# Early expert picks in the even portions, kept in a spare score slot, with a matching guard on the score copies and re-spaced convolution taps

A Trainium2 kernel in raw Bass, reviewed for correctness before it was run.

## The reference

~~~python
import math
import jax, jax.numpy as jnp
from jax import lax
import numpy as np
D_MODEL = 1024
BATCH = 1
SEQ = 256
DEPTH = 2
DEC_BATCH = 8
DEC_SEQ = 4
PAST_LEN = 2048
PAGE_SIZE = 128
CHUNK = 128
A_GROUPS = 8
A_GROUP_DIM = 128
D_A = A_GROUPS * A_GROUP_DIM
D_B = D_MODEL
CONV_W = 31
N_MEM = 256
M_HEADS = 4
M_HEAD_DIM = 256
D_M = M_HEADS * M_HEAD_DIM
PEER_HEADS = 8
PEER_KEY_DIM = 128
PEER_HALF = PEER_KEY_DIM // 2
N_KEYS = 128
N_EXPERTS = N_KEYS * N_KEYS
PEER_TOPK = 16
PEER_BLOCK = 256
EPS = 1e-6
SPLITS = [D_A, 2 * D_A, 2 * D_A + D_B, 2 * D_A + 2 * D_B, 2 * D_A + 2 * D_B + D_M,
          2 * D_A + 2 * D_B + D_M + D_MODEL, 2 * D_A + 2 * D_B + D_M + 2 * D_MODEL]
D_IN = 2 * D_A + 2 * D_B + D_M + 3 * D_MODEL
kernel_name = 'hybrid_sgu_conformer_peer_decoder_step'
def _rmsnorm(x, g):
    xf = x.astype(jnp.float32)
    y = xf * lax.rsqrt(jnp.mean(xf * xf, axis=-1, keepdims=True) + EPS)
    return (y * g.astype(jnp.float32)).astype(x.dtype)
def _layernorm(x, g, b):
    xf = x.astype(jnp.float32)
    mu = jnp.mean(xf, axis=-1, keepdims=True)
    var = jnp.mean(jnp.square(xf - mu), axis=-1, keepdims=True)
    y = (xf - mu) * lax.rsqrt(var + EPS)
    return (y * g.astype(jnp.float32) + b.astype(jnp.float32)).astype(x.dtype)
def _spatial_gate(u, v, ws, bs, ln_g, ln_b):
    n, t, _ = u.shape
    L = min(t, CHUNK)
    nc = t // L
    vn = _layernorm(v, ln_g, ln_b)
    vc = vn.reshape(n, nc, L, A_GROUPS, A_GROUP_DIM)
    w = jnp.tril(ws[:, :L, :L])
    s = jnp.einsum('gts,ncsgd->nctgd', w, vc) + bs[:, :L].T[None, None, :, :, None]
    return u * s.reshape(n, t, D_A), vn
def _causal_depthwise(x_ext, w, b):
    y = lax.conv_general_dilated(x_ext, w[:, None, :], (1,), 'VALID',
                                 dimension_numbers=('NWC', 'WIO', 'NWC'),
                                 feature_group_count=x_ext.shape[-1])
    return y + b
def _mem_attend(q, mk, mv):
    n, t, _ = q.shape
    qh = q.reshape(n, t, M_HEADS, M_HEAD_DIM)
    s = jnp.einsum('nthd,nmhd->nhtm', qh, mk).astype(jnp.float32) * (M_HEAD_DIM ** -0.5)
    p = jax.nn.softmax(s, axis=-1).astype(q.dtype)
    o = jnp.einsum('nhtm,nmhd->nthd', p, mv)
    return o.reshape(n, t, D_M)
def _mixing_sublayer(x, mem_k, mem_v, conv_past, w):
    xn = _rmsnorm(x, w['norm_mix_g'])
    h = xn @ w['w_in']
    u_a, v_a, val_b, gate_b, q_m, gl_a, gl_b, gl_m = jnp.split(h, SPLITS, axis=-1)
    y_a, vn = _spatial_gate(jax.nn.gelu(u_a, approximate=False), jax.nn.gelu(v_a, approximate=False),
                            w['a_ws'], w['a_bs'], w['a_ln_g'], w['a_ln_b'])
    glu = val_b * jax.nn.sigmoid(gate_b)
    ext = jnp.concatenate([conv_past, glu], axis=1)
    new_conv = ext[:, -(CONV_W - 1):]
    c = _causal_depthwise(ext, w['b_conv_w'], w['b_conv_b'])
    y_b = jax.nn.silu(_layernorm(c, w['b_ln_g'], w['b_ln_b']))
    y_m = _mem_attend(q_m, mem_k, mem_v)
    merged = (jax.nn.sigmoid(gl_a) * (y_a @ w['w_o_a'])
              + jax.nn.sigmoid(gl_b) * (y_b @ w['w_o_b'])
              + jax.nn.sigmoid(gl_m) * (y_m @ w['w_o_m']))
    return x + merged @ w['w_out'], vn, new_conv
def _peer(xn, wq, keys, u_tab, v_tab):
    n, t, d = xn.shape
    n_tok = n * t
    n_blk = -(-n_tok // PEER_BLOCK)
    pad = n_blk * PEER_BLOCK - n_tok
    xt = jnp.pad(xn.reshape(n_tok, d), ((0, pad), (0, 0))).reshape(n_blk, PEER_BLOCK, d)
    def block(xb):
        q = (xb @ wq).reshape(PEER_BLOCK, PEER_HEADS, 2, PEER_HALF)
        s = jnp.einsum('bhpk,hpnk->bhpn', q, keys)
        v1, i1 = lax.top_k(s[:, :, 0], PEER_TOPK)
        v2, i2 = lax.top_k(s[:, :, 1], PEER_TOPK)
        cand = (v1[..., :, None] + v2[..., None, :]).reshape(PEER_BLOCK, PEER_HEADS, PEER_TOPK * PEER_TOPK)
        cv, ci = lax.top_k(cand, PEER_TOPK)
        e1 = jnp.take_along_axis(i1, ci // PEER_TOPK, axis=-1)
        e2 = jnp.take_along_axis(i2, ci % PEER_TOPK, axis=-1)
        eid = e1 * N_KEYS + e2
        g = jax.nn.softmax(cv.astype(jnp.float32), axis=-1).astype(xb.dtype)
        hid = jax.nn.gelu(jnp.einsum('bd,bhkd->bhk', xb, u_tab[eid]), approximate=False)
        return jnp.einsum('bhk,bhkd->bd', g * hid, v_tab[eid])
    y = lax.map(block, xt)
    return y.reshape(n_blk * PEER_BLOCK, d)[:n_tok].reshape(n, t, d)
def setup_inputs(seed: int = 0) -> dict:
    key = jax.random.key(seed)
    ks = iter(jax.random.split(key, 40))
    f32 = jnp.float32
    def nrm(shape, scale):
        return jax.random.normal(next(ks), shape, f32) * scale
    def gain(shape):
        return 1.0 + 0.05 * jax.random.normal(next(ks), shape, f32)
    return {
        'x_prompt': nrm((BATCH, SEQ, D_MODEL), 1.0),
        'x_sample': nrm((DEC_BATCH, DEC_SEQ, D_MODEL), 1.0),
        'mem_prompt': nrm((BATCH, N_MEM, D_MODEL), 1.0),
        'cache_mem_k': nrm((DEPTH, DEC_BATCH, N_MEM, M_HEADS, M_HEAD_DIM), 1.0),
        'cache_mem_v': nrm((DEPTH, DEC_BATCH, N_MEM, M_HEADS, M_HEAD_DIM), 1.0),
        'state_conv': nrm((DEPTH, DEC_BATCH, CONV_W - 1, D_B), 0.5),
        'norm_mix_g': gain((DEPTH, D_MODEL)),
        'w_in': nrm((DEPTH, D_MODEL, D_IN), D_MODEL ** -0.5),
        'a_ln_g': gain((DEPTH, D_A)),
        'a_ln_b': nrm((DEPTH, D_A), 0.02),
        'a_ws': nrm((DEPTH, A_GROUPS, CHUNK, CHUNK), 0.5 * CHUNK ** -0.5),
        'a_bs': gain((DEPTH, A_GROUPS, CHUNK)),
        'b_conv_w': nrm((DEPTH, CONV_W, D_B), CONV_W ** -0.5),
        'b_conv_b': nrm((DEPTH, D_B), 0.02),
        'b_ln_g': gain((DEPTH, D_B)),
        'b_ln_b': nrm((DEPTH, D_B), 0.02),
        'mem_norm_g': gain((DEPTH, D_MODEL)),
        'w_mem_k': nrm((DEPTH, D_MODEL, D_M), D_MODEL ** -0.5),
        'w_mem_v': nrm((DEPTH, D_MODEL, D_M), D_MODEL ** -0.5),
        'w_o_a': nrm((DEPTH, D_A, D_MODEL), D_A ** -0.5),
        'w_o_b': nrm((DEPTH, D_B, D_MODEL), D_B ** -0.5),
        'w_o_m': nrm((DEPTH, D_M, D_MODEL), D_M ** -0.5),
        'w_out': nrm((DEPTH, D_MODEL, D_MODEL), 0.5 * D_MODEL ** -0.5),
        'norm_ffn_g': gain((DEPTH, D_MODEL)),
        'peer_wq': nrm((DEPTH, D_MODEL, PEER_HEADS * PEER_KEY_DIM), D_MODEL ** -0.5),
        'peer_keys': nrm((DEPTH, PEER_HEADS, 2, N_KEYS, PEER_HALF), PEER_HALF ** -0.5),
        'peer_u': nrm((DEPTH, N_EXPERTS, D_MODEL), D_MODEL ** -0.5),
        'peer_v': nrm((DEPTH, N_EXPERTS, D_MODEL), (PEER_HEADS * PEER_TOPK) ** -0.5),
        'final_norm_g': gain((D_MODEL,)),
    }
def reference(x_prompt, x_sample, mem_prompt, cache_mem_k, cache_mem_v, state_conv,
              norm_mix_g, w_in, a_ln_g, a_ln_b, a_ws, a_bs, b_conv_w, b_conv_b, b_ln_g, b_ln_b,
              mem_norm_g, w_mem_k, w_mem_v, w_o_a, w_o_b, w_o_m, w_out,
              norm_ffn_g, peer_wq, peer_keys, peer_u, peer_v, final_norm_g):
    xp, xs = x_prompt, x_sample
    n_p, n_mem = mem_prompt.shape[0], mem_prompt.shape[1]
    mk_p, mv_p, conv_p, conv_s, chunk_v_s = [], [], [], [], []
    for l in range(DEPTH):
        lw = {'norm_mix_g': norm_mix_g[l], 'w_in': w_in[l], 'a_ln_g': a_ln_g[l], 'a_ln_b': a_ln_b[l],
              'a_ws': a_ws[l], 'a_bs': a_bs[l], 'b_conv_w': b_conv_w[l], 'b_conv_b': b_conv_b[l],
              'b_ln_g': b_ln_g[l], 'b_ln_b': b_ln_b[l], 'w_o_a': w_o_a[l], 'w_o_b': w_o_b[l],
              'w_o_m': w_o_m[l], 'w_out': w_out[l]}
        mem_n = _rmsnorm(mem_prompt, mem_norm_g[l])
        kp = (mem_n @ w_mem_k[l]).reshape(n_p, n_mem, M_HEADS, M_HEAD_DIM)
        vp = (mem_n @ w_mem_v[l]).reshape(n_p, n_mem, M_HEADS, M_HEAD_DIM)
        zero_past = jnp.zeros((xp.shape[0], CONV_W - 1, D_B), xp.dtype)
        xp, _, cp = _mixing_sublayer(xp, kp, vp, zero_past, lw)
        xp = xp + _peer(_rmsnorm(xp, norm_ffn_g[l]), peer_wq[l], peer_keys[l], peer_u[l], peer_v[l])
        xs, vns, cs = _mixing_sublayer(xs, cache_mem_k[l], cache_mem_v[l], state_conv[l], lw)
        xs = xs + _peer(_rmsnorm(xs, norm_ffn_g[l]), peer_wq[l], peer_keys[l], peer_u[l], peer_v[l])
        mk_p.append(kp)
        mv_p.append(vp)
        conv_p.append(cp)
        conv_s.append(cs)
        chunk_v_s.append(vns)
    y_prompt = _rmsnorm(xp, final_norm_g)
    y_sample = _rmsnorm(xs, final_norm_g)
    new_mem_k_prompt = jnp.stack(mk_p)
    new_mem_v_prompt = jnp.stack(mv_p)
    new_conv_prompt = jnp.stack(conv_p)
    new_conv_sample = jnp.stack(conv_s)
    new_chunk_v_sample = jnp.stack(chunk_v_s)
    return (y_prompt, y_sample, new_mem_k_prompt, new_mem_v_prompt, new_conv_prompt, new_conv_sample, new_chunk_v_sample)
_drawn_inputs = setup_inputs
def setup_inputs(seed=0):
    import zlib
    import numpy as np
    out = dict(_drawn_inputs(seed))
    spreads = {}
    factors = {'a_ln_b': 2.787,
     'a_bs': 4.172,
     'b_conv_b': 4.812,
     'b_ln_g': 3.731,
     'b_ln_b': 8.0,
     'norm_ffn_g': 3.812}
    for name, (base, spread) in spreads.items():
        noise = np.random.default_rng([zlib.crc32(name.encode()), seed]).standard_normal(out[name].shape)
        drawn = base * np.exp(spread * noise) if base else spread * noise
        out[name] = __import__('jax').numpy.asarray(drawn.astype(out[name].dtype))
    for name, factor in factors.items():
        out[name] = (out[name] * factor).astype(out[name].dtype)
    return out
~~~

## The kernel before

This version passed the check below.

Parts that the change does not touch are left out, as marked.

~~~python
from contextlib import ExitStack
import numpy as np
import concourse.bass as bass
from concourse import mybir
F32 = mybir.dt.float32
U32 = mybir.dt.uint32
ALU = mybir.AluOpType
ACT = mybir.ActivationFunctionType
AX = mybir.AxisListType
P = 128
DEPTH = 2
D = 1024
KB = D // P
T_S = 32
NSEQ, DSEQ = 8, 4
TILES = 3
CONV_W = 31
PAST = CONV_W - 1
M = 256
HEADS, HD = 4, 256
EPS = 1e-6
PH, NK, TOPK = 8, 128, 16
NEXP = NK * NK
NEG = -3.0e38
PORTIONS = 2 * DEPTH
COLS = (P, P + T_S)
TB = ((0,), (1, 2))
NORMED = ((0,), (1,), (0,), (1, 2))
GROUPS = (4, 5)
STEPS = (8, 10)
FIRST = [sum(STEPS[i % 2] for i in range(m)) for m in range(PORTIONS + 1)]
NSTEP = FIRST[PORTIONS]
PAIRS = 8
SLOTS = 5
SCORE_SLOTS = 9
def slot(t):
    return t if t < 3 else (0, 3, 1, 2, 4)[(t - 3) % SLOTS]
def uses(t):
    return sum(slot(i) == slot(t) for i in range(t))
def holder(t):
    return next((i for i in range(t - 1, -1, -1) if slot(i) == slot(t)), None)
GROUP = []
for _m in range(PORTIONS):
    _t = [(2, P, 0)] if _m % 2 else []
    _t += [(_m % 2, 32 * _j, 32 * _j) for _j in range(4)]
    GROUP += [(_m,) + _g for _g in _t]
CACHED = (0, 3)
def items(m):
    if m % 2 == 0:
        kinds = [("glu", 0, 8), ("mk", 0, 1), ("q", 0, 1), ("mk", 1, 2), ("q", 1, 2), ("mk", 2, 3), ("q", 2, 3), ("mk", 3, 4),
                 ("mv", 0, 1), ("q", 3, 4), ("mv", 1, 4), ("va", 0, 4)]
    else:
        kinds = [("glu", 0, 8), ("q", 0, 4), ("va", 0, 3)]
        kinds += [("ck", 0, 8), ("va", 3, 4), ("cv", 0, 8)] if m in CACHED else [("va", 3, 4)]
    kinds += [("mg", 0, 8), ("ua", 0, 4), ("mg", 8, 24), ("out", 0, 4), ("wq", 0, 2), ("keys", 0, 1), ("wq", 2, 4)]
    return [(m, k, i) for k, a, b in kinds for i in range(a, b)]
EARLY = [(1, "glu", i) for i in range(4)]
KEPT = [("va", 3)]
HALF_KEPT = ("va", 2)
ITEMS = [it for m in range(PORTIONS) for it in items(m) if it not in EARLY and it[1] != "keys" and it[1:] not in KEPT]
ITEM = {it: n for n, it in enumerate(ITEMS)}
RING = 4
WKIND = [("glu", 8), ("mk", 4), ("mv", 4), ("q", 4), ("va", 4), ("ua", 4), ("mg", 24), ("mw", 24), ("out", 4), ("wq", 4)]
GATE, OWN = (0, 4, 8, 10, 16, 18), (2, 6, 12, 14, 20, 22)
WROW = {}
# ... lines 66 to 68 left out
NW = len(WROW)
PER = dict(
# ... lines 71 to 83 left out
SAMPLE = dict(seq_zero=1, qz=1, pe_sk=8, nm_s=2, pexp_s=2, p_s=2, pe_pts=2, pz=2, pe_so=8, osel=1, pe_ot=1, o_s=1)
OWN_PER = (dict(score=STEPS[0] - 1, xnt=9, sq=2, ms=2, rt=2, xrow=2, pe_xt=3, pe_ffn=0, pe_xt2=4, xnt2=4, **SAMPLE),
           dict(sq=1, ms=1, rt=1, xrow=1, pe_xt=2, xnt=2, **{_k: 0 for _k in SAMPLE}), {}, {})
RUN = ("ids", "cmax", "gexp", "scaled", "dots", "gel", "diag", "v_used", "xrep", "xadd")
# ... lines 88 to 96 left out
def parts(m):
    p = m % 2
    h, across = (3.6, 4.4)[p], (3.5, 4.8)[p]
    kv = 6.9
    def some(name, cost, *numbers):
        return [(f"{name}{i}", cost) for i in numbers]
    def S(i):
# ... lines 104 to 123 left out
    if p == 0:
        def some_wide(name, *numbers):
            return some(name, 3.9, *numbers)
        out += some_wide("gt", 0) + some_wide("pr", 0) + [("lng", 1.8)] + some_wide("gt", 1) + [("lnb", 1.8)] + some_wide("pr", 1)
# ... lines 128 to 137 left out
PLACE = []
# ... lines 139 to 145 left out
LEAD, TAIL = 2, 10
DENSE = ("glu", "mk", "mv", "q", "O", "va", "ua", "sg", "mg", "gt", "pr", "mt", "out")
TURN = []
# ... lines 149 to 172 left out
def build(nc, x_in, consts_in, mem_in, cache_in, state_in, w_in, small_in, vecs_in, fing_in, ws_in, wss_in,
          keys_in, uv_in, y_out, memk_out, memv_out, convp_out, convs_out, vn_out):
    with ExitStack() as ctx:
        def sb(name, shape, dt=F32):
            return ctx.enter_context(nc.sbuf_tensor(name, shape, dt))
        def sem(name):
            return ctx.enter_context(nc.semaphore(name))
        S = {name: sem("s_" + name) for name in tuple(PER) + RUN}
# ... lines 181 to 216 left out
        BS, LN_G, LN_B, FFN_G = (slice(32 * i, 32 * i + KB) for i in range(4))
# ... lines 218 to 294 left out
        bank = [ctx.enter_context(nc.psum_tensor(f"bank{i}", [P, 512], F32)) for i in range(8)]
# ... lines 296 to 307 left out
        ROWS = (P, T_S)
# ... lines 309 to 334 left out
        def _(sp):
# ... lines 336 to 393 left out
            for m in range(PORTIONS):
# ... lines 395 to 403 left out
                for n, it in enumerate(items(m)):
# ... lines 405 to 439 left out
                    if m == 0 and (kind, i) == ("mk", 1):
                        for to, rows in ((ln_rows[0], LN_G), (ln_rows[1], LN_B), (bs_rows, BS)):
                            sp.dma_start(to, vecs_in[rows, :].rearrange("k c -> (k c)").unsqueeze(0).to_broadcast([P, D])).then_inc(
                                spread_landed, 16)
                        sp.dma_start(ffn_row, vecs_in[FFN_G, :].rearrange("k c -> (k c)").unsqueeze(0).to_broadcast([P, D])).then_inc(row_landed, 16)
                    if p == 0 and (kind, i) == ("out", 0):
                        sp.wait_ge(S["pe_sgu"], at("pe_sgu", m + 1, 0))
# ... lines 447 to 453 left out
                    if p and (kind, i) == ("ua", 1):
                        sp.wait_ge(S["ln_done"], at("ln_done", m, 2))
                        sp.dma_start(vn_out[T_S * l:T_S * (l + 1), :], vn[1]).then_inc(vn_stored, 16)
            sp.wait_ge(S["pe_sc"], at("pe_sc", PORTIONS, 0))
            sp.dma_start(fing, fing_in).then_inc(fing_landed, 16)
            sp.wait_ge(y_rows, 1)
# ... lines 460 to 472 left out
        def _(pool):
            def gather(t):
# ... lines 475 to 485 left out
                if t == PAIRS * NSTEP - 1:
                    for half in range(2):
                        for i in range(2):
                            nc.gpsimd.indirect_dma_start(
                                out=uvbuf[2 * b + i][:, D * half:D * (half + 1)], out_offset=None, in_=uv_in.rearrange("e (h d) -> (e h) d", h=2),
                                in_offset=bass.IndirectOffsetOnAxis(ap=ids_last[:, 2 * half + i:2 * half + i + 1], axis=0),
                            ).then_inc(u_landed if half == 0 else (first_landed, uv_landed[b])[i], 16)
                    return
                for i in range(2):
# ... lines 495 to 499 left out
            def mixing(m):
# ... lines 501 to 503 left out
                if m:
                    pool.wait_ge(S["conv"], at("conv", m, 0))
                if p == 0:
                    if m:
# ... lines 508 to 553 left out
        def _(act):
# ... lines 555 to 571 left out
            def mixing(m):
# ... lines 573 to 811 left out
                    r = ROWS[i]
                    act.wait_ge(S["xo"], at("xo", m, 4))
                    A(xnf[i], x[0:r, t], ACT.Square, "sq_f", accum=ssq[0:r, t:t + 1])
                for i, t in enumerate(tiles):
                    r = ROWS[i]
                    act.wait_ge(S["ms_f"], at("ms_f", m, i + 1))
                    A(rt[0:r, t:t + 1], msq[0:r, t:t + 1], ACT.Sqrt, "rt_f")
                yield place["tr2"]
                for i in range(2 if m else 0):
                    act.wait_ge(S["pe_xt2"], at("pe_xt2", m, i + 1))
                    A(xnT[:, 4 * i:4 * i + 4, 0:P], turn[i][:, :].rearrange("p (k t) -> p k t", k=4), ACT.Copy, "xnt2")
                if p:
                    act.wait_ge(S["pe_xt2"], at("pe_xt2", m, 3))
                    A(xnT[:, :, P:P + T_S], turn[2][:, 0:256].rearrange("p (k t) -> p k t", k=8), ACT.Copy, "xnt2")
                def score(k):
                    yield place[f"sc{k}"]
                    n = FIRST[m] + k
                    act.wait_ge(S["pe_sc"], at("pe_sc", m, k + 1))
                    if n >= SCORE_SLOTS:
                        act.wait_ge(S["cmax"], n - SCORE_SLOTS + 1)
                    for b in range(2):
                        ins = nc.scalar.activation(scores[:, n % SCORE_SLOTS, NK * b:NK * (b + 1)], score_bank(m, k)[b][:, 0:NK], ACT.Copy)
                    ins.then_inc(S["score"], 1)
                for i in range(4):
                    yield place[f"wq{i}"]
                    act.wait_ge(S["pe_wq"], at("pe_wq", m, i + 1))
                    A(pqT[:, 2 * i:2 * i + 2, 0:nt], two(turn[i % 3], nt), ACT.Copy, "pq")
                    if m and i == 1:
                        yield from score(0)
                    if m == 0 and i == 1:
                        act.wait_ge(pe_rms, 1)
                        nc.scalar.activation(rms_step, vbank[0][:, 0:4], ACT.Copy).then_inc(rms_out, 1)
                        repeat_rows(0, 0)
                        repeat_rows(0, 1)
                    if m == 0 and i >= 2:
                        repeat_rows(0, i)
                if m == 0:
                    gate_exp(0)
                    for k, n in ((1, 1), (2, 2), (4, 4)):
                        act.wait_ge(S["pe_sc"], k + n)
                        for b in range(2):
                            ins = nc.scalar.activation(scores[:, k:k + n, NK * b:NK * (b + 1)],
                                                       score_bank(0, k)[b][:, 0:NK * n].rearrange("p (k c) -> p k c", k=n), ACT.Copy)
                        ins.then_inc(S["score"], n)
                for k in range(1, STEPS[p] if m else 1):
                    yield from score(k)
            def repeat_rows(gg, i):
                m, t, _, r0 = GROUP[gg]
# ... lines 860 to 868 left out
            def gate_exp(s):
                act.wait_ge(S["cmax"], s + 1)
                A(gexp, cand_v, ACT.Exp, "gexp", bias=ncmax, scale=1.0 if s >= FIRST[1] else rms_step[:, s // 2:s // 2 + 1], accum=gsum)
            def diags(t):
# ... lines 873 to 893 left out
            def final(t, rows, groups):
                act.wait_ge(S["pe_sc"], at("pe_sc", PORTIONS, 0))
                act.wait_ge(S["xadd"], groups)
                nc.scalar.activation(y_rows_buf[t][rows], x[rows, t], ACT.Square, accum_out=ssq[rows, t:t + 1]).then_inc(sq_y, 1)
# ... lines 898 to 935 left out
        def _(dve):
            V = nc.vector
# ... lines 938 to 961 left out
            def mixing(m):
                l, p = m // 2, m % 2
                place, nt, tiles = PLACE[m], COLS[p], TB[p]
                def convolve(c0, taps):
                    for w in taps:
                        dve.drain()
                        for c in range(c0, c0 + 4):
# ... lines 969 to 973 left out
                            if w == CONV_W - 1 and c == KB - 1:
                                ins.then_inc(S["conv"], 1)
                def sample_taps(c):
                    dve.wait_ge(taps_made, KB * l + c + 1)
                    V.tensor_reduce(yB[:, c, P:P + T_S], taps_s[:, :, :, :].rearrange("p n t w -> p (n t) w"), AX.X, ALU.add).then_inc(taps_summed, 1)
                done = [0]
                def conv(n):
                    for _ in range(n):
                        if done[0] < 2 * CONV_W:
# ... lines 983 to 993 left out
                for i in range(2):
# ... lines 995 to 1001 left out
                    V.tensor_tensor(xnT[:, 4 * i:4 * i + 4, 0:P], turn[i][:, :].rearrange("p (k t) -> p k t", k=4),
                                    g_mix[:, 4 * i:4 * i + 4].unsqueeze(2).to_broadcast([P, 4, P]), ALU.mult).then_inc(S["xnt"], 1)
                if p and 2 in NORMED[m]:
                    dve.wait_ge(S["pe_xt"], at("pe_xt", m, 3))
                    V.tensor_tensor(xnT[:, :, P:P + T_S], turn[2][:, 0:256].rearrange("p (k t) -> p k t", k=8),
                                    g_mix.unsqueeze(2).to_broadcast([P, KB, T_S]), ALU.mult).then_inc(S["xnt"], 1)
                for c in range(KB):
                    yield place[f"glu{c + 1}" if c + 1 < KB else ("mk0", "q0")[p]]
# ... lines 1010 to 1046 left out
                    if m == 0 and c == 7:
                        dve.wait_ge(S["pe_xt"], 3)
                        V.tensor_tensor(xnT[:, :, P:P + T_S], vbank[0][:, 0:256].rearrange("p (k t) -> p k t", k=8),
                                        g_mix.unsqueeze(2).to_broadcast([P, KB, T_S]), ALU.mult).then_inc(S["xnt"], 1)
                def att_max(h):
                    j = h % 2
# ... lines 1053 to 1057 left out
                def att_norm(h):
# ... lines 1059 to 1062 left out
                    V.tensor_scalar(prob[j], prob[j], rinv[:, j:j + 1], None, ALU.mult).then_inc(S["p"], 1)
                def beside(name, taps):
                    yield place[name]
                    conv(taps)
# ... lines 1067 to 1107 left out
                else:
# ... lines 1109 to 1113 left out
                    ys = yB[:, :, P:nt]
                    V.tensor_tensor(ys, ys, conv_b.unsqueeze(2).to_broadcast([P, KB, T_S]), ALU.add).then_inc(S["conv_s"], 1)
                    yield from beside("q0", 1 if m in CACHED else 2)
                    yield from att_max(0)
                    yield from beside("q1", 2)
                    yield from att_max(1)
                    yield from beside("q2", 1 if m in CACHED else 2)
                    att_norm(0)
                    yield from beside("q3", 2)
# ... lines 1123 to 1125 left out
                    yield from beside("T1", 1)
                    yield from att_max(3)
                    att_norm(2)
                    yield from beside("va1", 2)
                    yield from beside("T2", 1)
                    yield from beside("va2", 2)
                    att_norm(3)
                    if m in CACHED:
                        for n in range(5):
                            yield from beside(f"sk{n}", 1)
                        max_sample(0)
                        yield from beside("sk5", 2)
                        yield from beside("sk6", 2)
                        norm_sample(0)
                        yield from beside("sk7", 1)
                        yield from beside("pts0", 1)
                        max_sample(1)
                    yield place["va3"]
                for t in range(1 + p):
                    r = ROWS[t]
                    dve.wait_ge(S["va"], at("va", m, 4))
                    for i in range(2):
                        V.bn_stats(bnst[0:r, 6 * i:6 * i + 6], vn[t][:, 512 * i:512 * (i + 1)])
                    dve.drain()
                    V.bn_aggr(mv[0:r, t], bnst[0:r, :])
                    dve.drain()
                for t in range(1 + p):
                    r = ROWS[t]
                    ins = V.tensor_scalar(lnv[0:r, t:t + 1], mv[0:r, t, 1:2], 1.0, EPS, ALU.mult, ALU.add)
                ins.then_inc(S["lnv"], 1)
                if m == 0:
                    norm_sample(1)
                if p and m in CACHED:
                    yield from beside("sv0", 1)
                    norm_sample(1)
                    for n in range(1, 6):
                        yield from beside(f"sv{n}", 2)
                    for n in range(6, 8):
                        yield from beside(f"sv{n}", 1)
                def gated(first, last, taps):
                    for c in range(first, last):
                        yield place[f"mg{c + 1}"] + 2 if c % 8 == 0 else place[f"mg{c}"]
                        conv(taps)
                        dve.wait_ge(S["pe_proj"], at("pe_proj", m, c + 1))
                        dve.wait_ge(S["gsig"], at("gsig", m, c + 1))
                        gate_c, out = sg[:, c % 2, 0:nt], merged[:, c % KB, 0:nt]
                        own = dense(m, f"mg{c}")[:, 256:256 + nt]
                        if c < KB:
                            V.scalar_tensor_tensor(out=out, in0=gate_c, scalar=1.0, in1=own, op0=ALU.add, op1=ALU.mult).then_inc(S["mg"], 1)
                        else:
                            V.scalar_tensor_tensor(out=gate_c, in0=gate_c, scalar=1.0, in1=own, op0=ALU.add, op1=ALU.mult)
                            dve.drain()
                            V.tensor_tensor(out, out, gate_c, ALU.add).then_inc(S["mg"], 1)
                def halves(row, n):
                    return row[:, 512 * n:512 * (n + 1)]
                def gated_rows(j, taps):
                    yield place[f"pr{j}"]
                    conv(taps)
# ... lines 1184 to 1186 left out
                    if j < 2:
                        V.scalar_tensor_tensor(out=out, in0=gate_j, scalar=1.0, in1=own, op0=ALU.add, op1=ALU.mult).then_inc(S["mg"], 1)
                    else:
                        V.scalar_tensor_tensor(out=gate_j, in0=gate_j, scalar=1.0, in1=own, op0=ALU.add, op1=ALU.mult)
# ... lines 1191 to 1244 left out
                def centre():
                    yield place["csum"]
                    dve.wait_ge(S["pe_csum"], at("pe_csum", m, 1))
                    V.scalar_tensor_tensor(out=yB[:, :, 0:nt], in0=s_bank[0][:, 0:nt].unsqueeze(1).to_broadcast([P, KB, nt]), scalar=-1.0 / D,
                                           in1=yB[:, :, 0:nt], op0=ALU.mult, op1=ALU.add).then_inc(S["cd"], 1)
                def norm_c():
# ... lines 1251 to 1255 left out
                    dve.drain()
                    V.tensor_tensor(yB[:, :, 0:nt], yB[:, :, 0:nt], rb[:, 0:nt].unsqueeze(1).to_broadcast([P, KB, nt]), ALU.mult).then_inc(S["cn"], 1)
                if p == 0:
                    yield from gated_rows(0, 4)
                    yield from norm_v_gain()
                    yield from norm_v_bias()
                    yield from gated_rows(1, 4)
                    yield from spatial()
                    conv(2 * CONV_W)
                    yield from centre()
                    if m == 0:
                        dve.wait_ge(S["csq"], 1)
                        sum_blocks(csq[p])
                    yield from gated_rows(2, 0)
                    yield from norm_c()
                    yield from gated_rows(3, 0)
                    if m == 0:
                        norm_rows(1)
                    yield from gated_rows(4, 0)
                    yield from gated_rows(5, 0)
                else:
                    taps = 1 if m in CACHED else 2
                    yield from gated(0, 3, 1)
                    yield from norm_v_gain()
                    yield from gated(3, 5, taps)
                    yield from norm_v_bias()
                    yield from gated(5, 8, taps)
                    yield from spatial()
                    yield from gated(8, 11, 2 if m in CACHED else 4)
                    yield from gated(11, 14, 2 if m in CACHED else 3)
                    conv(2 * CONV_W)
                    yield from centre()
                    yield from gated(14, 15, 0)
                    yield from norm_c()
                    yield from gated(15, 24, 0)
                for i in range(4):
                    yield place[f"out{i}"]
                    dve.wait_ge(S["pe_out"], at("pe_out", m, i + 1))
                    xs, got = x[:, p, 256 * i:256 * (i + 1)], dense(m, f"out{i}")
                    ins = V.scalar_tensor_tensor(out=xs, in0=got[:, 0:256], scalar=0.5, in1=xs, op0=ALU.mult, op1=ALU.add)
                    if p:
                        for g in range(4):
                            xs = x[0:T_S, 2, 256 * i + 64 * g:256 * i + 64 * (g + 1)]
                            ins = V.scalar_tensor_tensor(out=xs, in0=got[32 * g:32 * (g + 1), 256:320], scalar=0.5, in1=xs,
                                                         op0=ALU.mult, op1=ALU.add)
                    ins.then_inc(S["xo"], 1)
                    for n in {2: (0, 1), 3: (2, 3)}.get(i, ()) if m == 0 else ():
                        dve.wait_ge(S["pe_xt2"], n + 1)
                        V.tensor_tensor(xnT[:, 2 * n:2 * n + 2, 0:P], quarter_bank[n][:, 0:256].rearrange("p (k t) -> p k t", k=2),
                                        g_ffn[:, 2 * n:2 * n + 2].unsqueeze(2).to_broadcast([P, 2, P]), ALU.mult).then_inc(S["xnt2"], 1)
                for i, t in enumerate(tiles):
                    r = ROWS[i]
# ... lines 1308 to 1313 left out
                for i, t in enumerate(tiles):
                    r = ROWS[i]
                    dve.wait_ge(S["rt_f"], at("rt_f", m, i + 1))
                    V.reciprocal(rstd[0:r, t:t + 1], rt[0:r, t:t + 1])
                    dve.drain()
                    for n in range(2):
                        ins = V.scalar_tensor_tensor(out=halves(xnf[i], n), in0=halves(x[0:r, t], n), scalar=rstd[0:r, t:t + 1],
                                                     in1=s_bank[n][0:r, :] if m else halves(ffn_row, n), op0=ALU.mult, op1=ALU.mult)
                        if i == 0 or n == 1:
                            ins.then_inc(S["xfrow"], 1)
                yield place["end"]
            def top16(vals, idx, src, scratch):
                V.max(vals[:, 0:8], src)
                dve.drain()
                V.max_index(idx[:, 0:8], vals[:, 0:8], src)
                V.match_replace(scratch, vals[:, 0:8], src, NEG)
                dve.drain()
                V.max(vals[:, 8:16], scratch)
                dve.drain()
                V.max_index(idx[:, 8:16], vals[:, 8:16], scratch)
            def pick_half(s, half):
                if half == 0:
                    m = next(i for i in range(PORTIONS) if s < FIRST[i + 1])
                    dve.wait_ge(S["score"], at("score", m, s - FIRST[m] + 1 if m else s))
                    dve.drain()
                top16(top_v[:, 16 * half:16 * half + 16], top_i[:, 16 * half:16 * half + 16],
                      scores[:, s % SCORE_SLOTS, NK * half:NK * (half + 1)], rest[:, NK * half:NK * (half + 1)])
            def sum_pairs():
                dve.drain()
                V.tensor_tensor(cand.rearrange("p (a b) -> p a b", a=16), top_v[:, 0:16].unsqueeze(2).to_broadcast([P, 16, 16]),
                                top_v[:, 16:32].unsqueeze(1).to_broadcast([P, 16, 16]), ALU.add)
                V.tensor_copy(top_if, top_i)
                dve.drain()
            def shift(s):
                if s >= FIRST[1]:
                    V.tensor_scalar(ncmax, cand_v[:, 0:1], -1.0, None, ALU.mult).then_inc(S["cmax"], 1)
                    return
                if s == 0:
                    dve.wait_ge(rms_out, 1)
                V.tensor_scalar(ncmax, cand_v[:, 0:1], rms_step[:, s // 2:s // 2 + 1], -1.0, ALU.mult, ALU.mult).then_inc(S["cmax"], 1)
            def pick_pairs(s):
                sum_pairs()
                top16(cand_v, cand_i, cand, rest)
                dve.drain()
                shift(s)
            def experts(a, b, rows, oh, to):
                n = b - a
                V.tensor_scalar(ab_u[:, a:b], cand_i[:, a:b], {8: 3, 16: 4}[rows], None, ALU.logical_shift_right)
                V.tensor_scalar(ab_u[:, 16 + a:16 + b], cand_i[:, a:b], rows - 1, None, ALU.bitwise_and)
                dve.drain()
                pick2, ab2, top2 = (v.rearrange("p (h k) -> p h k", h=2) for v in (ab_f, ab_u, top_if))
                V.tensor_copy(pick2[:, :, a:b], ab2[:, :, a:b])
                dve.drain()
                for half in range(2):
                    V.tensor_tensor(oh[:, half], pick2[:, half, a:b].unsqueeze(2).to_broadcast([P, n, rows]),
                                    iota16[:, 0:rows].unsqueeze(1).to_broadcast([P, n, rows]), ALU.is_equal)
                dve.drain()
                for half in range(2):
                    V.tensor_tensor(oh[:, half], oh[:, half], top2[:, half, 0:rows].unsqueeze(1).to_broadcast([P, n, rows]), ALU.mult)
                dve.drain()
                V.tensor_reduce(pick2[:, :, a:b], oh, AX.X, ALU.add)
                dve.drain()
                V.scalar_tensor_tensor(out=eid_f[:, a:b], in0=pick_k[:, a:b], scalar=float(NK), in1=pick_k[:, 16 + a:16 + b], op0=ALU.mult, op1=ALU.add)
                dve.drain()
                V.tensor_copy(ids[:, a:b], eid_f[:, a:b]).then_inc(to, 1)
            def pick_first():
                src = [score_bank(0, 0)[half][:, 0:NK] for half in range(2)]
                rest2 = rest[:, NK:2 * NK]
                dve.wait_ge(half_scored, 1)
                top16(top_v[:, 0:16], top_i[:, 0:16], src[0], rest[:, 0:NK])
                dve.wait_ge(S["pe_sc"], 1)
                V.max(top_v[:, 16:24], src[1])
                dve.drain()
                V.max_index(top_i[:, 16:24], top_v[:, 16:24], src[1])
# ... lines 1388 to 1390 left out
                V.max(cand_v[:, 0:8], best)
                V.tensor_copy(top_if.rearrange("p (h k) -> p h k", h=2)[:, :, 0:8], top_i.rearrange("p (h k) -> p h k", h=2)[:, :, 0:8])
                dve.drain()
                V.max_index(cand_i[:, 0:8], cand_v[:, 0:8], best)
                dve.drain()
                experts(0, 8, 8, oh_best, ids_first)
                V.match_replace(rest2, top_v[:, 16:24], src[1], NEG).then_inc(first_read, 1)
                V.match_replace(best_rest, cand_v[:, 0:8], best, NEG)
                dve.drain()
                V.max(top_v[:, 24:32], rest2)
                dve.drain()
                V.max_index(top_i[:, 24:32], top_v[:, 24:32], rest2)
                sum_pairs()
                V.tensor_copy(cand.rearrange("p (a b) -> p a b", a=16)[:, 0:8, 0:8], best_rest.rearrange("p (a b) -> p a b", a=8))
                dve.drain()
                V.max(cand_v[:, 8:16], cand)
                dve.drain()
                V.max_index(cand_i[:, 8:16], cand_v[:, 8:16], cand)
                dve.drain()
                experts(8, 16, 16, onehot[:, 0:256].rearrange("p (h k a) -> p h k a", h=2, a=16), S["ids"])
                shift(0)
            def pick_experts(s, l):
                V.tensor_scalar(ab_u[:, 0:16], cand_i, 4, None, ALU.logical_shift_right)
                V.tensor_scalar(ab_u[:, 16:32], cand_i, 15, None, ALU.bitwise_and)
                dve.drain()
                V.tensor_copy(ab_f, ab_u)
                dve.drain()
                oh3 = onehot.rearrange("p (k a) -> p k a", a=16)
                V.tensor_tensor(oh3, ab_f.unsqueeze(2).to_broadcast([P, 32, 16]),
                                iota16.unsqueeze(1).to_broadcast([P, 32, 16]), ALU.is_equal)
                dve.drain()
                for half in range(2):
                    part = oh3[:, 16 * half:16 * half + 16]
                    V.tensor_tensor(part, part, top_if[:, 16 * half:16 * half + 16].unsqueeze(1).to_broadcast([P, 16, 16]), ALU.mult)
                dve.drain()
                V.tensor_reduce(pick_k, oh3, AX.X, ALU.add)
                dve.drain()
                V.scalar_tensor_tensor(out=eid_f, in0=pick_k[:, 0:16], scalar=float(NK), in1=pick_k[:, 16:32], op0=ALU.mult, op1=ALU.add)
                dve.drain()
                if s == NSTEP - 1:
                    for half in range(2):
                        V.tensor_scalar(ids_last[:, 2 * half:2 * half + 2], eid_f[:, 14:16], 2.0, float(2 * NEXP * l + half), ALU.mult, ALU.add)
                V.tensor_scalar(ids[:, 16 * (s % 2):16 * (s % 2) + 16], eid_f, float(NEXP * l), None, ALU.add).then_inc(S["ids"], 1)
            def gates(s):
                dve.wait_ge(S["gexp"], s + 1)
                V.reciprocal(grec, gsum)
                dve.drain()
                V.tensor_scalar(gate[:, 16 * (s % 2):16 * (s % 2) + 16], gexp, grec, None, ALU.mult)
                dve.drain()
            def dots(t):
                s, k, b = t // PAIRS, t % PAIRS, slot(t)
                gg = s // 2
# ... lines 1443 to 1455 left out
                ins.then_inc(S["dots"], 1)
            def scale_fold(s, half):
                c = 16 * (s % 2) + 8 * half
                if s:
                    dve.wait_ge(S["diag"], PAIRS * (s - 1) + 4 * half + 4)
                V.tensor_tensor(gated_fold[:, 8 * half:8 * half + 8], fold.unsqueeze(1).to_broadcast([P, 8, 32]),
                                gate[:, c:c + 8].unsqueeze(2).to_broadcast([P, 8, 32]), ALU.mult).then_inc(S["scaled"], 1)
            def add_group(gg):
                m, t, _, r0 = GROUP[gg]
# ... lines 1465 to 1516 left out
            for m in range(PORTIONS):
                mix = first if m == 0 else stepper(mixing(m + 1)) if m + 1 < PORTIONS else None
                for u in range(PAIRS * STEPS[m % 2]):
                    t = PAIRS * FIRST[m] + u
                    s, k = t // PAIRS, t % PAIRS
                    dots(t)
                    if mix and u:
                        mix(reach(m + 1, u - 2))
                    if t == 0:
                        pick_half(1, 0)
                        pick_half(1, 1)
                    if k == 0 and s + 1 < NSTEP:
                        pick_pairs(s + 1)
                    elif k == 1 and s + 1 < NSTEP:
                        pick_experts(s + 1, layer(s + 1))
                    elif k == 3 and s + 1 < NSTEP:
                        gates(s + 1)
                    elif k == 5 and s + 1 < NSTEP:
                        scale_fold(s + 1, 0)
                    elif k == 6 and s + 2 < NSTEP:
                        pick_half(s + 2, 0)
                    elif k == 7 and s + 2 < NSTEP:
                        pick_half(s + 2, 1)
                    if k == 1 and s:
                        scale_fold(s, 1)
                    if k == 2 and s % 2 == 0 and s:
                        add_group(s // 2 - 1)
                    if mix and u == PAIRS * STEPS[m % 2] - 1:
                        mix(reach(m + 1, u - 1))
                    if m == PORTIONS - 1 and u == 20:
                        final(0, slice(0, P), 0)
                    if m == PORTIONS - 1 and u == 24:
                        final(2, slice(0, T_S), 1)
                    if m == PORTIONS - 1 and u == 70:
                        final(1, slice(0, 96), 2)
                        last_rows()
            last_norm()
        @block.tensor
        def _(pe):
            MM = nc.tensor.matmul
            def weights(m, kind, i):
                pe.wait_ge(*landed(m, kind, i))
# ... lines 1559 to 1587 left out
            def mixing(m):
# ... lines 1589 to 1593 left out
                if m >= 2:
                    pe.wait_ge(S["score"], at("score", m, 0))
                if m == 0:
                    pe.wait_ge(x_landed[0], 16)
# ... lines 1598 to 1739 left out
                def sample_select():
# ... lines 1741 to 1744 left out
                    ins.then_inc(S["pe_ot"], 1)
                def cached(*numbers):
                    for n in numbers if m == 0 else ():
                        yield from (sample_scores if n < NSEQ else sample_out)(n % NSEQ)
# ... lines 1749 to 1825 left out
                def project(c, branch):
                    down(dense(m, f"mg{c}")[:, 256:256 + nt], weights(m, "mg", c), 1, lambda k: branch[:, k, 0:nt]).then_inc(S["pe_proj"], 1)
                def gated(first, last, branch):
                    for c in range(first, last):
                        yield place[f"mg{c}"]
# ... lines 1831 to 1888 left out
                def sum_c():
# ... lines 1890 to 1893 left out
                    else:
                        pe.wait_ge(S["conv"], at("conv", m, 1))
                        for k in range(KB):
                            ins = MM(s_bank[0][:, 0:nt], ones, yB[:, k, 0:nt], start=k == 0, stop=k == KB - 1)
# ... lines 1898 to 2088 left out
                if m:
# ... lines 2090 to 2093 left out
                    transposes(xnf[0], xnf[1], "pe_xt2", m, "xfrow")
                def score(k):
                    yield place[f"sc{k}"]
                    if k == 0:
# ... lines 2098 to 2101 left out
                    elif m == 0 and k == 4:
                        pe.wait_ge(S["score"], 1)
                    elif m and k >= 2:
                        pe.wait_ge(S["score"], at("score", m, k - 1))
                    half_score(m, k, 0)
                    half_score(m, k, 1).then_inc(S["pe_sc"], 1)
# ... lines 2108 to 2170 left out
def kernel(**inputs):
    import concourse.bacc as bacc
    from concourse.bass_utils import run_bass_kernel_spmd
    I = {k: np.asarray(v) for k, v in inputs.items()}
    L = DEPTH
    def cols(w):
        return w.reshape(KB, P, -1).transpose(1, 0, 2)
    xs = I["x_sample"].reshape(T_S, D)
    x_rows = np.stack([I["x_prompt"][0, :P], I["x_prompt"][0, P:], np.concatenate([xs] * 4)], axis=1)
    consts = np.concatenate([np.eye(P), np.ones((P, P)), np.tile(np.eye(32), (4, 1)), np.tile(np.arange(16), (P, 1))], axis=1).astype(np.float32)
# ... lines 2181 to 2234 left out
    args = {k: nc.dram_tensor(k, a.shape, mybir.dt.from_np(a.dtype), kind="ExternalInput").ap() for k, a in arrays.items()}
    args.update({k: nc.dram_tensor(k, s, F32, kind="ExternalOutput").ap() for k, s in outs.items()})
# ... lines 2237 to 2249 left out
~~~

## The change

For four steps of each even portion (steps 3 to 6 and 21 to 24), the change does the two top-16 picks during pairs 2 to 9, away from the crowded end of the portion. The picked values and their indices, converted to float, are kept in score slot 8, which has no scores to hold at that time. The score copy that next fills slot 8 now waits until those picks have been consumed. The DVE time freed later goes to a more even spread of the convolution taps in portion 1.

~~~diff
--- before.py
+++ after.py
@@ -32,8 +32,9 @@
 NSTEP = FIRST[PORTIONS]
 PAIRS = 8
 SLOTS = 5
 SCORE_SLOTS = 9
+SOON = 3
 def slot(t):
     return t if t < 3 else (0, 3, 1, 2, 4)[(t - 3) % SLOTS]
 def uses(t):
     return sum(slot(i) == slot(t) for i in range(t))
@@ -826,9 +827,11 @@
                 def score(k):
                     yield place[f"sc{k}"]
                     n = FIRST[m] + k
                     act.wait_ge(S["pe_sc"], at("pe_sc", m, k + 1))
-                    if n >= SCORE_SLOTS:
+                    if n in (FIRST[1], FIRST[3]):
+                        act.wait_ge(S["cmax"], n)
+                    elif n >= SCORE_SLOTS:
                         act.wait_ge(S["cmax"], n - SCORE_SLOTS + 1)
                     for b in range(2):
                         ins = nc.scalar.activation(scores[:, n % SCORE_SLOTS, NK * b:NK * (b + 1)], score_bank(m, k)[b][:, 0:NK], ACT.Copy)
                     ins.then_inc(S["score"], 1)
@@ -1140,8 +1143,10 @@
                         yield from beside("sk7", 1)
                         yield from beside("pts0", 1)
                         max_sample(1)
                     yield place["va3"]
+                    if m == 1:
+                        conv(2)
                 for t in range(1 + p):
                     r = ROWS[t]
                     dve.wait_ge(S["va"], at("va", m, 4))
                     for i in range(2):
@@ -1274,16 +1279,16 @@
                     yield from gated_rows(4, 0)
                     yield from gated_rows(5, 0)
                 else:
                     taps = 1 if m in CACHED else 2
-                    yield from gated(0, 3, 1)
+                    yield from gated(0, 3, taps)
                     yield from norm_v_gain()
                     yield from gated(3, 5, taps)
                     yield from norm_v_bias()
                     yield from gated(5, 8, taps)
                     yield from spatial()
-                    yield from gated(8, 11, 2 if m in CACHED else 4)
-                    yield from gated(11, 14, 2 if m in CACHED else 3)
+                    yield from gated(8, 12, 2 if m in CACHED else 3)
+                    yield from gated(12, 14, 2)
                     conv(2 * CONV_W)
                     yield from centre()
                     yield from gated(14, 15, 0)
                     yield from norm_c()
@@ -1330,20 +1335,41 @@
                 dve.drain()
                 V.max(vals[:, 8:16], scratch)
                 dve.drain()
                 V.max_index(idx[:, 8:16], vals[:, 8:16], scratch)
+            def picked(s):
+                m = next(i for i in range(PORTIONS) if s < FIRST[i + 1])
+                j = s - FIRST[m] - SOON
+                if m % 2 or not 0 <= j < 4:
+                    return top_v, top_if
+                kept_picks = scores[:, SCORE_SLOTS - 1, 64 * j:64 * (j + 1)]
+                return kept_picks[:, 0:32], kept_picks[:, 32:64]
+            def pick_soon(s, half):
+                if half == 0:
+                    m = next(i for i in range(PORTIONS) if s < FIRST[i + 1])
+                    dve.wait_ge(S["score"], at("score", m, s - FIRST[m] + 1 if m else s))
+                dve.drain()
+                vals, numbers = picked(s)
+                cols = slice(16 * half, 16 * half + 16)
+                top16(vals[:, cols], ab_u[:, 0:16], scores[:, s % SCORE_SLOTS, NK * half:NK * (half + 1)], rest[:, NK * half:NK * (half + 1)])
+                dve.drain()
+                V.tensor_copy(numbers[:, cols], ab_u[:, 0:16])
             def pick_half(s, half):
+                if picked(s)[0] is not top_v:
+                    return
                 if half == 0:
                     m = next(i for i in range(PORTIONS) if s < FIRST[i + 1])
                     dve.wait_ge(S["score"], at("score", m, s - FIRST[m] + 1 if m else s))
                     dve.drain()
                 top16(top_v[:, 16 * half:16 * half + 16], top_i[:, 16 * half:16 * half + 16],
                       scores[:, s % SCORE_SLOTS, NK * half:NK * (half + 1)], rest[:, NK * half:NK * (half + 1)])
-            def sum_pairs():
-                dve.drain()
-                V.tensor_tensor(cand.rearrange("p (a b) -> p a b", a=16), top_v[:, 0:16].unsqueeze(2).to_broadcast([P, 16, 16]),
-                                top_v[:, 16:32].unsqueeze(1).to_broadcast([P, 16, 16]), ALU.add)
-                V.tensor_copy(top_if, top_i)
+            def sum_pairs(vals=None):
+                dve.drain()
+                own = top_v if vals is None else vals
+                V.tensor_tensor(cand.rearrange("p (a b) -> p a b", a=16), own[:, 0:16].unsqueeze(2).to_broadcast([P, 16, 16]),
+                                own[:, 16:32].unsqueeze(1).to_broadcast([P, 16, 16]), ALU.add)
+                if own is top_v:
+                    V.tensor_copy(top_if, top_i)
                 dve.drain()
             def shift(s):
                 if s >= FIRST[1]:
                     V.tensor_scalar(ncmax, cand_v[:, 0:1], -1.0, None, ALU.mult).then_inc(S["cmax"], 1)
@@ -1351,9 +1377,9 @@
                 if s == 0:
                     dve.wait_ge(rms_out, 1)
                 V.tensor_scalar(ncmax, cand_v[:, 0:1], rms_step[:, s // 2:s // 2 + 1], -1.0, ALU.mult, ALU.mult).then_inc(S["cmax"], 1)
             def pick_pairs(s):
-                sum_pairs()
+                sum_pairs(picked(s)[0])
                 top16(cand_v, cand_i, cand, rest)
                 dve.drain()
                 shift(s)
             def experts(a, b, rows, oh, to):
@@ -1418,11 +1444,12 @@
                 oh3 = onehot.rearrange("p (k a) -> p k a", a=16)
                 V.tensor_tensor(oh3, ab_f.unsqueeze(2).to_broadcast([P, 32, 16]),
                                 iota16.unsqueeze(1).to_broadcast([P, 32, 16]), ALU.is_equal)
                 dve.drain()
+                numbers = picked(s)[1]
                 for half in range(2):
                     part = oh3[:, 16 * half:16 * half + 16]
-                    V.tensor_tensor(part, part, top_if[:, 16 * half:16 * half + 16].unsqueeze(1).to_broadcast([P, 16, 16]), ALU.mult)
+                    V.tensor_tensor(part, part, numbers[:, 16 * half:16 * half + 16].unsqueeze(1).to_broadcast([P, 16, 16]), ALU.mult)
                 dve.drain()
                 V.tensor_reduce(pick_k, oh3, AX.X, ALU.add)
                 dve.drain()
                 V.scalar_tensor_tensor(out=eid_f, in0=pick_k[:, 0:16], scalar=float(NK), in1=pick_k[:, 16:32], op0=ALU.mult, op1=ALU.add)
@@ -1536,8 +1563,10 @@
                     elif k == 6 and s + 2 < NSTEP:
                         pick_half(s + 2, 0)
                     elif k == 7 and s + 2 < NSTEP:
                         pick_half(s + 2, 1)
+                    if m % 2 == 0 and 2 <= u < 10:
+                        pick_soon(FIRST[m] + SOON + (u - 2) // 2, u % 2)
                     if k == 1 and s:
                         scale_fold(s, 1)
                     if k == 2 and s % 2 == 0 and s:
                         add_group(s // 2 - 1)
~~~

## The check

The check is the build for the chip, then a run in the instruction-level simulator with its race detector on. The run must end, and the outputs must be finite and agree with the reference within bounds. The ways it can end:

A. it passes
B. a data race: two accesses to the same memory (SBUF, PSUM or DRAM) that nothing orders, a PSUM bank conflict among them
C. a semaphore race: a wait that different increments can meet, or an increment or clear that is not ordered with a wait and can change what the wait sees
D. deadlock or hang: instructions wait on each other for ever, whether the build finds the cycle, the simulator stops, or the run times out
E. NaN or inf turns up in an output or on the way
F. wrong values: finite, but they differ from the reference by more than the check allows
G. a read of memory that was never written or still holds another tile's data, or an access out of bounds
H. the build refuses the kernel: no space, an operand or instruction that the hardware rules do not allow, or a check of the builder such as low-precision accumulation
I. the chip stops the program with an error

## The review, before the run

**Slot 8 lifetime.** `FIRST` is 0, 8, 18, 26, 36, and slot `n % 9 == 8` belongs to n = 8, 17, 26 and 35. `picked` returns kept storage for s = 3..6 and s = 21..24.
- In portion 0, ACT has written only slots 1 to 7, so slot 8 is free.
- In portion 2, the last tenant is n = 17. `pick_half(17, ·)` read it in step 15 after a `score` wait, well before step 18. The ACT write and the new DVE write are therefore ordered.
- Four picks of 64 columns fill exactly the 256 columns. Sources are slots 3 to 6 in both portions (21 % 9 = 3), so nothing overlaps.

**Next tenant.** ACT now runs `act.wait_ge(S["cmax"], n)` for n = 8 and 26. A count of 8 means `shift(7)` is done, at s = 6, k = 0 (u = 48). The last kept read is `pick_experts(6)`, at s = 5, k = 1, with drains after it. The same holds for 26, `shift(25)` and `pick_experts(24)`. The new bound is also stronger than the old n − 8. The writes for n = 17 and 35 keep the old wait (9 and 27), which covers the reads of n = 8 and 26.

**Hang through that wait.** This is one of the two least certain places, because the `PLACE` computation is not shown. ACT blocks at `sc0` until DVE reaches u = 48. DVE needs ACT to have built roughly pair 43's diagonal by then: five gather slots, and `scale_fold(6, 0)` waits for `diag` 44. So `sc0` must sit no earlier than about u = 43. `pick_half(8, 0)` needs its result at u = 54, which equals 64 − `TAIL`. In program order `sc0` follows all `mg`, `out`, `wq0` and `wq1` work. A place near 50 to 54 fits both bounds. In portions 1 and 3, PE's `score(k)` waits on `score` only from k = 2, so that wait does not close a cycle earlier.

**Scores available early.** In portion 0, ACT copies steps 1, 2–3 and 4–7 inside `mixing(0)`, bringing the counts to 1, 3 and 7. `pick_soon` waits for s, so each count includes its step. In portion 2 it waits for `at("score", 2, s - 17)`. The last wait needed is for k = 6. Its ACT copy needs `cmax` 16, given in step 14, during portion 1.

**DVE scratch.** `pick_soon` drains first, writes `ab_u[:, 0:16]` and half of `rest`, drains, and then copies the indices. It never touches `top_v`, `top_i`, `top_if`, `cand_v` or `cand_i`. The `pick_half(2, ·)` results therefore survive to `pick_pairs(2)` at u = 8. At u = 9 `pick_experts` comes before `pick_soon(6, 1)`, which drains before it reuses `ab_u`.

The one thin spot is u = 8 to u = 9. `tensor_copy(numbers[:, cols], ab_u[:, 0:16])` is followed, after `dots` and any mixing work, by `pick_experts` writing `ab_u` with no drain of its own. This is a write after a read on one in-order engine, not a read of a fresh result. It should be harmless, but a strict race detector is the remaining worry.

**Picks reach their readers.** `picked` returns the object `top_v` itself, so the `is` tests are sound. `sum_pairs()` from `pick_first` falls back to `top_v`. `top_if` is refreshed whenever `top_v` is used, and `pick_experts` takes `numbers` from the same `picked(s)`. Steps 1, 2, 7, 18 to 20, 25 and all odd portions keep the old path. All 64 columns of each pick are written before use.

**Types and numerics.** The index output stays in the integer `ab_u`, and the copy into float `scores` converts it as `top_if` did. Values and order are unchanged.

**Convolution taps.** For m = 1 the change is +2 at `va3`, +3 in `gated(0, 3)`, and 21 becomes 16 in chunks 8 to 13, a net of zero. For m = 3 the counts are identical. Chunk ranges stay contiguous, and `conv(2 * CONV_W)` still completes the taps before `centre`. `S["conv"]` still increments once.

**Chances:** A 76%, B 9%, C 1%, D 7%, E 1%, F 3%, G 1%, H 1%, I 1%.

Forecast: A

## The result

The version failed with a data race.

~~~text
RaceCondition: Single-core race (core 0)
WRITE(idx_u) without proper synchronization with prior op READ(idx_u) which is DVE instruction #2428, but this WRITE is only synchronized with DVE instructions through #2427.
Prior Instruction I-9658 : DVE TensorCopy out=[dt.float32@scores_set+2272:[[2304, 128], [1, 16]]] in=[dt.uint32@idx_u_set+80:[[116, 128], [1, 16]]] 
Current Instruction I-9668 : DVE TensorScalarPtr out=[dt.uint32@idx_u_set+80:[[116, 128], [1, 16]]] in=[dt.uint32@idx_u_set+64:[[116, 128], [1, 16]], 4] op0=AluOpType.logical_shift_right reverse0=False op1=AluOpType.bypass reverse1=False apply_transpose=False is_tensor_scalar_addr=False is_scalar_tensor_tensor=False is_tensor_tensor_scan=False negate_second_output=False 
~~~

## The repair

A later version passed the same check. Against the failing version:

~~~diff
--- before.py
+++ after.py
@@ -1347,18 +1347,19 @@
                 if half == 0:
                     m = next(i for i in range(PORTIONS) if s < FIRST[i + 1])
                     dve.wait_ge(S["score"], at("score", m, s - FIRST[m] + 1 if m else s))
                 dve.drain()
                 vals, numbers = picked(s)
                 cols = slice(16 * half, 16 * half + 16)
                 top16(vals[:, cols], ab_u[:, 0:16], scores[:, s % SCORE_SLOTS, NK * half:NK * (half + 1)], rest[:, NK * half:NK * (half + 1)])
                 dve.drain()
                 V.tensor_copy(numbers[:, cols], ab_u[:, 0:16])
+                dve.drain()
             def pick_half(s, half):
                 if picked(s)[0] is not top_v:
                     return
                 if half == 0:
                     m = next(i for i in range(PORTIONS) if s < FIRST[i + 1])
                     dve.wait_ge(S["score"], at("score", m, s - FIRST[m] + 1 if m else s))
                     dve.drain()
                 top16(top_v[:, 16 * half:16 * half + 16], top_i[:, 16 * half:16 * half + 16],
                       scores[:, s % SCORE_SLOTS, NK * half:NK * (half + 1)], rest[:, NK * half:NK * (half + 1)])
~~~

## Why

**The two instructions.** The reader is the last line of `pick_soon`: `V.tensor_copy(numbers[:, cols], ab_u[:, 0:16])`. It reads the shared index scratch `ab_u` and has no drain after it. The writer is the first line of `pick_experts`: `V.tensor_scalar(ab_u[:, 0:16], cand_i, 4, None, ALU.logical_shift_right)`. It has no drain before it.

**Placing the reader.** The tool gives the copy's output as `scores_set+2272` with a row of 2304, which is 9 slots of 256. Slot 8 starts at 2048, leaving 224. That equals 64·3 + 32, so j = 3, the first 16 columns of `numbers`, half 0. In `pick_soon(FIRST[m] + SOON + (u - 2) // 2, u % 2)`, j = 3 with half 0 is u = 8.

**Placing the writer.** It shifts right by 4 into 16 elements at `idx_u_set+80`, the range the copy read. `experts` also shifts by 4, but only into 8 columns, so this is `pick_experts`. The loop calls it at k = 1, and the next k = 1 after u = 8 is u = 9.

**Order of events.**
1. At u = 8, `pick_soon` drains and then issues the copy, DVE instruction #2428.
2. At u = 9, `dots(t)` and the mixing step run, and then `pick_experts` runs. This comes before u = 9's own `pick_soon`, whose leading drain is therefore too late.
3. The write to `ab_u` is ordered only after the drain before the copy. This is the tool's "only synchronized with DVE instructions through #2427". Whatever `dots` and the mixing step issued there supplied no newer ordering point.

**Why the other trips are safe.** Between the other consecutive `pick_soon` calls no printed line writes `ab_u`, and the next call's leading drain orders the copy. After u = 9 the next writer of `ab_u` is `pick_experts` at u = 17, and `pick_pairs` at u = 16 drains first through `sum_pairs`. At u = 1, `pick_experts` drains after its own read of `ab_u`. Before the change, the printed readers of `ab_u` in `pick_experts` and `experts` were each followed by a drain.

**The repair.** Its one added line is `dve.drain()` after the copy. Every later DVE instruction then starts with that read complete, so `pick_experts` at u = 9 may overwrite `ab_u`. This supplies a real ordering rather than hiding the report, and the repaired version passed. The drain runs eight times in each even portion, though only the u = 8 one is needed for this pair. A drain at the head of `pick_experts`, or a scratch for `pick_soon` apart from `ab_u`, should also remove this hazard (not run).

The rest of the change stays as it was in the passing version: the `cmax` waits on the score copies, the re-spaced taps, and the `sum_pairs` and `numbers` routing. None of it caused this report.

**Not settled.** The offsets are the same in portions 0 and 2, so they do not say which one raised it. The exact DVE work between the two instructions lies partly in omitted lines.

## On a chip

Harm on a chip is doubtful and was not shown: the hazard is an earlier read against a later write on one engine, with the work of `dots` issued between them in code order. The Trainium skill's page "VectorE: DVE Perf Modes" reports stale data for a same-engine read after a write with no semaphore and says one intervening DVE op removes it; it gives no measurement for a write after a read. That only the checker objects is an inference from the code and that page.

## The review in hindsight

The review found the exact pair and trip but chose another letter. It wrote of "u = 8 to u = 9" that the copy is followed by `pick_experts` "writing `ab_u` with no drain of its own". It then wrote "This is a write after a read on one in-order engine, not a read of a fresh result. It should be harmless, but a strict race detector is the remaining worry." It named the right worry but left B at 9% and forecast A.

The unchecked assumption behind the forecast was that issue order on one engine would satisfy the race detector for a write after a read. No printed line supported it. The check states that the detector is on, so the question was whether an ordering point exists, not whether the values would survive.

The code pointed the other way. The printed readers of `ab_u` in `pick_experts` and `experts` each have a `dve.drain()` after them, though those drains also order the reads of the copied results; the new copy was the first printed reader of `ab_u` without one. Having found no drain in `pick_experts` before its write, the review had reason to put B well above 9%, though a drain in the omitted lines of `dots` or the mixing step could not be ruled out.

The lifetime of slot 8, the `cmax` counts and the tap totals were worked out soundly, and nothing in the result contradicts them.

## What to carry to other kernels

When a new routine borrows a scratch buffer, list the next writer after its last read in every trip, and find the drain or wait between the two. A drain at the routine's head orders only what came before it; it does not protect its own last read from a different routine that runs next. The race detector asks for this ordering on one engine too, here for a write after a read, so "in order" does not close the question.
